# A change to a kernel

A Trainium2 kernel in raw Bass. Each change is traced through the code before it is run; then its result is given, and at the end why.

## The inputs

From the reference program:

~~~python
D_MODEL = 1024
BATCH = 1
SEQ = 1024
DEPTH = 1
N_META = 16
BLOCK = 128
SB_HEADS = 8
SB_HEAD_DIM = 64
SB_WIDTH = SB_HEADS * SB_HEAD_DIM
HG_HEADS = 4
HG_EXPAND = 128
HG_HEAD_DIM = 128
HG_F_WIDTH = HG_HEADS * HG_EXPAND
HG_WIDTH = HG_HEADS * HG_HEAD_DIM
MIX_WIDTH = SB_WIDTH + HG_WIDTH
IN_WIDTH = 3 * SB_WIDTH + 2 * HG_F_WIDTH + 2 * HG_WIDTH
D_FF = -(-8 * D_MODEL // (3 * 256)) * 256
RMS_EPS = 1e-6
kernel_name = "hymba_stickbreak_hgrn2_hybrid"
_drawn_inputs = setup_inputs
def setup_inputs(seed: int = 0) -> dict:
    key = jax.random.key(seed)
    ks = jax.random.split(key, 16)
    f32 = jnp.float32
    nrm = lambda k, shape, s: jax.random.normal(k, shape, f32) * s
    return {
        "x": nrm(ks[0], (BATCH, SEQ, D_MODEL), 1.0),
        "meta_tokens": nrm(ks[1], (N_META, D_MODEL), 1.0),
        "norm1_g": 1.0 + nrm(ks[2], (DEPTH, D_MODEL), 0.02),
        "w_in": nrm(ks[3], (DEPTH, D_MODEL, IN_WIDTH), D_MODEL ** -0.5),
        "sb_norm_g": 1.0 + nrm(ks[4], (DEPTH, SB_WIDTH), 0.02),
        "hg_norm_g": 1.0 + nrm(ks[5], (DEPTH, HG_WIDTH), 0.02),
        "hg_lb_logits": nrm(ks[6], (DEPTH + 1, HG_F_WIDTH), 0.5),
        "w_out": nrm(ks[7], (DEPTH, MIX_WIDTH, D_MODEL), MIX_WIDTH ** -0.5),
        "norm2_g": 1.0 + nrm(ks[8], (DEPTH, D_MODEL), 0.02),
        "w_gate": nrm(ks[9], (DEPTH, D_MODEL, D_FF), D_MODEL ** -0.5),
        "w_up": nrm(ks[10], (DEPTH, D_MODEL, D_FF), D_MODEL ** -0.5),
        "w_down": nrm(ks[11], (DEPTH, D_FF, D_MODEL), D_FF ** -0.5),
        "final_norm_g": 1.0 + nrm(ks[12], (D_MODEL,), 0.02),
    }
def setup_inputs(seed=0):
    import zlib
    import numpy as np
    out = dict(_drawn_inputs(seed))
    spreads = {}
    factors = {'sb_norm_g': 4.888, 'hg_norm_g': 7.726, 'norm2_g': 4.975, 'final_norm_g': 2.889}
    for name, (base, spread) in spreads.items():
        noise = np.random.default_rng([zlib.crc32(name.encode()), seed]).standard_normal(out[name].shape)
        drawn = base * np.exp(spread * noise) if base else spread * noise
        out[name] = __import__('jax').numpy.asarray(drawn.astype(out[name].dtype))
    for name, factor in factors.items():
        out[name] = (out[name] * factor).astype(out[name].dtype)
    return out
~~~

## The kernel

This version passes the check below. Parts that the changes do not touch are left out, as marked.

~~~python
import concourse.bass as bass
from concourse import mybir
from contextlib import ExitStack
F32 = mybir.dt.float32
F32R = mybir.dt.float32r
BF16 = mybir.dt.bfloat16
I32 = mybir.dt.int32
ALU = mybir.AluOpType
ACT = mybir.ActivationFunctionType
P = 128
D = 1024
SEQ = 1024
META = 16
L = SEQ + META
KT = D // P
TT = SEQ // P
# ... lines 17 to 28 left out
HALF = 512
UNIT = 4
LEVELS = [1, 2, 4, 8, 16, 32, 64]
class Signal:
    def __init__(self, sem, credit=0):
        self.sem, self.credit = sem, credit
    def done(self, n):
        return n + self.credit
# ... lines 37 to 40 left out
PIECES = []
# ... lines 42 to 45 left out
OFFSETS = {1: L - 272, 2: 512}
def place_of(n):
    _, b, lo, hi, _, _ = PIECES[n]
    off = OFFSETS.get(b, 0)
    return slice(off + lo, off + hi)
# ... lines 51 to 55 left out
PER_PAIR = len(PIECES) // 4
def key_tiles(lo, hi):
    tiles = [(META + P * j, j) for j in range(TT) if lo <= META + P * j < hi]
    return tiles + ([(0, TT)] if lo == 0 else [])
# ... lines 60 to 62 left out
HEAD_USES = ["a0", "a1", "a2", "b0", "b1", "b2", "bt0", "bt1", "bm", "q0", "q1", "g0", "g1"]
# ... lines 64 to 66 left out
THIRDS = [slice(0, 352), slice(352, 704), slice(704, L)]
FIRST_USES = ["a0", "b0", "a1", "b1", "a2", "b2"] + HEAD_USES[6:]
USES = [(j, u) for j in range(8) for u in (FIRST_USES if j == 0 else HEAD_USES if j < 4 else
                                 PAIR_USES if j == 4 else NEXT_USES if j == 5 else LATE_USES)]
USE = {ju: n for n, ju in enumerate(USES)}
# ... lines 72 to 87 left out
for _pair, _fill in enumerate((FIRST_FILL, LATER_FILL, LATER_FILL)):
    for _m, _parts in _fill.items():
        FILL.setdefault(_pair * PER_PAIR + _m, []).extend((5 + _pair, _part) for _part in _parts)
# ... lines 91 to 111 left out
def hybrid_layer(nc, x, meta, norm1_g, w_in, sb_g, hg_g, lb_logits, w_out, norm2_g,
# ... lines 113 to 121 left out
    with ctx:
        def sb(name, shape, dt=F32, stack=ctx):
            return stack.enter_context(nc.sbuf_tensor(name, shape, dt))
# ... lines 125 to 153 left out
        with ExitStack() as heads:
            mixed = sb("mixed", [P, KT, SEQ], stack=heads)
            bq = sb("bq", [P, 2, SEQ], stack=heads)
# ... lines 157 to 180 left out
            with ExitStack() as at:
                beta = sb("beta", [P, 2, 2, L], stack=at)
                probs = sb("probs", [P, 2, 2, L], stack=at)
                probs_t = sb("probs_t", [P, 2, HALF], stack=at)
# ... lines 185 to 240 left out
        def bank(n, w=HALF, rows=P):
            return ps[0:rows, n * HALF:n * HALF + w]
# ... lines 243 to 246 left out
        KEY_HALVES = [slice(0, P // 2), slice(P // 2, P)]
# ... lines 248 to 273 left out
        p_done, p_evac = signal("p_done"), signal("p_evac")
# ... lines 275 to 293 left out
        pt_first, pt_second = signal("pt_first"), signal("pt_second")
# ... lines 295 to 325 left out
        class Norm:
            def __init__(self, name, src, dst, square, a_hi, a_lo):
                self.a_hi, self.a_lo = a_hi, a_lo
                self.src, self.dst, self.square = src, dst, square
                self.summed, self.rooted = signal(name + "_summed"), signal(name + "_rooted")
                self.inverted, self.normed = signal(name + "_inverted"), signal(name + "_normed", 2)
                self.turned = signal(name + "_turned", 2)
                self.hi, self.lo = signal(name + "_hi"), signal(name + "_lo", 4)
            def cols(self, t, rows):
                return META_COLS if rows == META else bass.ts(t, P)
            def stats(self, act, t, s, rows=P):
                act.wait_ge(self.normed.sem, self.normed.free(t + 1))
                nc.scalar.activation(self.square[0:rows, s], self.src(t, s, rows), ACT.Square,
                                     accum_out=ssq[0:rows, s:s + 1]).then_inc(self.summed.sem, 1)
                act.wait_ge(self.summed.sem, self.summed.done(t + 1))
                nc.scalar.activation(std[0:rows, s:s + 1], ssq[0:rows, s:s + 1], ACT.Sqrt,
                                     scale=1.0 / D, bias=eps[0:rows]).then_inc(self.rooted.sem, 1)
            def high(self, act, t, s, rows=P):
                act.wait_ge(self.turned.sem, self.turned.done(t + 1))
                for b in range(2):
                    src = bank(2 * s + b).rearrange("p (k t) -> p k t", k=4)[:, :, 0:rows]
                    nc.scalar.activation(self.a_hi[:, 4 * b:4 * b + 4, self.cols(t, rows)], src, ACT.Copy)\
                        .then_inc(self.hi.sem, 1)
            def scale(self, dve, t, s, rows=P):
                dve.wait_ge(self.rooted.sem, self.rooted.done(t + 1))
                nc.vector.reciprocal(rstd[0:rows, s:s + 1], std[0:rows, s:s + 1]).then_inc(self.inverted.sem, 1)
                dve.wait_ge(self.inverted.sem, self.inverted.done(t + 1))
                dve.wait_ge(self.turned.sem, self.turned.free(t + 1))
                nc.vector.scalar_tensor_tensor(self.dst[0:rows, s], self.src(t, s, rows), rstd[0:rows, s:s + 1],
                                               gain[0:rows], ALU.mult, ALU.mult).then_inc(self.normed.sem, 1)
            def low(self, dve, t, s, rows=P):
                for b in range(2):
                    dve.wait_ge(self.hi.sem, self.hi.done(2 * t + b + 1))
                    src = bank(2 * s + b).rearrange("p (k t) -> p k t", k=4)[:, :, 0:rows]
                    c = self.cols(t, rows)
# ... lines 361 to 363 left out
            def transposes(self, pe, t, s, rows=P):
                pe.wait_ge(self.normed.sem, self.normed.done(t + 1))
                pe.wait_ge(self.lo.sem, self.lo.free(2 * t + 2))
                for k in range(KT):
                    last = nc.tensor.transpose(bank(2 * s + k // 4)[:, (k % 4) * P:(k % 4) * P + rows],
                                               self.dst[0:rows, s, k * P:(k + 1) * P], ident[0:rows, 0:rows])
                last.then_inc(self.turned.sem, 1)
        def rows_of(t):
            return P if t < TT else META
        n1 = Norm("n1", lambda t, s, rows: x_in[:, t, :] if t < TT else x_meta[:], x_norm, x_sq, act_hi, act_lo)
        def load_chunk(sp, name):
# ... lines 375 to 378 left out
            dst = w_raw[:].rearrange("p (k n) -> p k n", k=KT)
# ... lines 380 to 382 left out
            elif kind == "B" and j >= 4:
                parts = [(dst, w_in_v[:, :, SBQ + (j - 4) * P:SBQ + (j - 2) * P])]
            else:
                two = {"A": (HGF, HGI), "B": (HGQ, HGG)}[kind] if j < 4 else (SBK, SBV)
                parts = [(dst[:, :, b * P:(b + 1) * P], w_in_v[:, :, c + j % 4 * P:c + (j % 4 + 1) * P])
# ... lines 388 to 391 left out
        def copy_part(name, c):
            return nc.scalar.activation(slots[slot_of(name)][0][:, c], w_raw[:, c], ACT.Copy)
# ... lines 394 to 412 left out
        def bank_of(n):
            return (5, 7)[n % 2] if USES[n][0] < 5 else 7
        def project(pe, j, u, piece=None):
# ... lines 416 to 421 left out
            if not piece:
                back = 2 if USES[n][0] < 5 else 1
                if n >= back:
                    pe.wait_ge(p_evac.sem, p_evac.done(n - back + 1))
                    if j == 5 and u == "a0":
                        pe.wait_ge(p_evac.sem, p_evac.done(n))
# ... lines 428 to 441 left out
            elif kind == "bt":
                pe.wait_ge(p_evac.sem, p_evac.done(USE[j, "b2"] + 1))
# ... lines 444 to 450 left out
        def evacuate(act, j, u):
# ... lines 452 to 460 left out
            elif kind == "a":
                own = min(cols.stop, SEQ) - cols.start
                last = nc.scalar.activation(bf[:, par, META + cols.start:META + cols.start + own],
                                            bank(b, own), ACT.Copy)
                if own < w:
                    last = nc.scalar.activation(bf[:, par, 0:META], bank(b, w)[:, own:], ACT.Copy)
            elif kind in ("b", "bt"):
                last = nc.scalar.activation(bv[:, par, cols], bank(b, w), ACT.Copy)
            elif kind == "bm":
                last = nc.scalar.activation(bv_meta[0:META, par], bank(b, P, META), ACT.Copy)
            elif kind == "q":
                last = nc.scalar.activation(bq[:, par, cols], bank(b), ACT.Copy)
# ... lines 473 to 478 left out
            last.then_inc(p_evac.sem, 1)
        def right(ap, h):
            return ap.rearrange("p (b two j) -> p b two j", two=2, j=h)[:, :, 1, :]
        def unit_scores(pe, n):
# ... lines 483 to 495 left out
            for c in range(UNIT):
                cc = slice(half * HALF + c * P, half * HALF + (c + 1) * P)
                for rows in KEY_HALVES:
                    nc.tensor.matmul(bank(0)[rows, c * P:(c + 1) * P],
                                     bk[:, par, cc.start + rows.start:cc.start + rows.stop], bq[:, par, cc],
                                     start=True, stop=True)
            for l, h in enumerate(LEVELS):
                for c in range(UNIT):
# ... lines 504 to 506 left out
                    for rows in KEY_HALVES:
                        last = nc.tensor.matmul(bank(1 + l // 2)[rows, a:a + P // 2], keys[:, rows],
# ... lines 509 to 527 left out
        def unit_sums(pe, n):
            pe.wait_ge(h_square.sem, h_square.done(n + 1))
            for c in range(UNIT):
                for rows in QUARTERS:
                    last = nc.tensor.matmul(bank(4)[rows, 2 * P + c:2 * P + c + 1],
                                            (kd_nat, scores)[n % 2][:, c * P + rows.start:c * P + rows.stop],
# ... lines 534 to 590 left out
        def recurrence_scalar(act):
            def keys(n):
# ... lines 593 to 597 left out
                nc.scalar.activation(kd_nat[:], bank(6), ACT.Copy).then_inc(k_nat.sem, 1)
            def outputs(n):
# ... lines 600 to 603 left out
                nc.scalar.activation(mixed[:, MIX_HG + head, X_PARTS[half]], bank(0), ACT.Copy)\
# ... lines 605 to 611 left out
            for h in range(-1, HG_HEADS):
# ... lines 613 to 633 left out
                if j < HG_HEADS:
                    act.wait_ge(meta_turned.sem, meta_turned.done(j + 1))
                    nc.scalar.activation(meta_rows[:], bank(6, P, META), ACT.Copy).then_inc(meta_nat.sem, 1)
# ... lines 637 to 646 left out
        def tree_steps(dve, n):
            head, half = UNITS[n]
            cols = X_PARTS[half]
            q, f, k = bq[:, head % 2, cols], bf[:, head % 2, cols], bk[:, head % 2, cols]
# ... lines 651 to 684 left out
        def recurrence_vector(dve):
            def place(n):
# ... lines 687 to 705 left out
                for m, h in enumerate(LEVELS):
                    dst = right(scores[:], h)
                    src = masked[:, m * 2 * P:(m + 1) * 2 * P].rearrange("p (a j) -> p a j", j=h)
                    dve.wait_ge(placed.sem, placed.done(12 * n + 5 + m))
                    nc.vector.tensor_tensor(dst, dst, src, ALU.add).then_inc(placed.sem, 1)
# ... lines 711 to 720 left out
                                                   bank(6)[:, c * P:(c + 1) * P], ALU.mult, ALU.add)\
                        .then_inc(advanced.sem, 1)
                dve.wait_ge(advanced.sem, advanced.done(4 * n + 4))
            def invert(n):
                dve.wait_ge(h_root.sem, h_root.done(n + 1))
                c = slice(4 * (n % 2), 4 * (n % 2) + 4)
                nc.vector.reciprocal(inv[:, c], root[:, c]).then_inc(h_inv.sem, 1)
            def widen(n):
                dve.wait_ge(h_inv.sem, h_inv.done(n + 1))
                dve.wait_ge(h_sum.sem, h_sum.done(n + 1))
                dve.wait_ge(grown.sem, grown.done(n + 1 + (1 - n % 2)))
                c = slice(4 * (n % 2), 4 * (n % 2) + 4)
                nc.vector.tensor_copy((kd_nat, scores)[n % 2][:].rearrange("p (c t) -> p c t", c=UNIT),
                                      inv[:, c].unsqueeze(2).to_broadcast([P, UNIT, P])).then_inc(h_wide.sem, 1)
            def finish(n):
                head, half = UNITS[n]
                m = mixed[:, MIX_HG + head, X_PARTS[half]]
                dve.wait_ge(h_spread.sem, h_spread.done(n + 1))
                nc.vector.scalar_tensor_tensor(m, m, hgg[:, head:head + 1], bank(1 + n % 2), ALU.mult, ALU.mult)\
                    .then_inc(h_scaled.sem, 1)
                dve.wait_ge(h_scaled.sem, h_scaled.done(n + 1))
                nc.vector.tensor_tensor(m, m, gate_buf[head % 2][:, X_PARTS[half]], ALU.mult)\
                    .then_inc(h_mixed.sem, 1)
            def prepare(j):
                par = j % 2
                dve.wait_ge(p_evac.sem, p_evac.done(USE[j, "a2"] + 1))
                nc.vector.tensor_scalar(bf[:, par], bf[:, par], one_minus[:, j:j + 1], lower[:, j:j + 1],
                                        ALU.mult, ALU.add)
                nc.vector.tensor_scalar(bk[:, par], bk[:, par], one_minus[:, j:j + 1], None, ALU.mult)\
                    .then_inc(gates.sem, 1)
                dve.wait_ge(gates.sem, gates.done(j + 1))
                if j:
                    dve.wait_ge(meta_turned.sem, meta_turned.done(j))
                nc.vector.memset(meta_decay[:, META - 1:META], 1.0)
                nc.vector.tensor_tensor_scan(meta_decay[:, 0:META - 1][:, ::-1], bf[:, par, SEQ + 1:L][:, ::-1],
                                             ones[:, 0:META - 1], 1.0, ALU.mult, ALU.mult).then_inc(meta_k.sem, 1)
                dve.wait_ge(meta_k.sem, meta_k.done(2 * j + 1))
                nc.vector.tensor_tensor(meta_decay[:, META:], bk[:, par, SEQ:L], meta_decay[:, 0:META],
                                        ALU.mult).then_inc(meta_k.sem, 1)
                dve.wait_ge(p_evac.sem, p_evac.done(USE[j, "q1"] + 1))
                tree_steps(dve, 2 * j)
            dve.wait_ge(fills.sem, 1)
            for h in range(-1, HG_HEADS):
                j = h + 1
                if h >= 0:
                    low_chunk(dve, ("B", j))
                    place(2 * h)
                    tree_steps(dve, 2 * h + 1)
                    invert(2 * h)
                low_chunk(dve, ("A", j + 1))
                if h >= 0:
                    place(2 * h + 1)
                    widen(2 * h)
                if j < HG_HEADS:
                    prepare(j)
                    dve.wait_ge(meta_grown.sem, meta_grown.done(j + 1))
                    if j:
                        dve.wait_ge(o_done.sem, o_done.done(2 * j))
                    nc.vector.tensor_copy(state[:, 0], bank(6, P)).then_inc(started.sem, 1)
                if h >= 0:
                    invert(2 * h + 1)
                    widen(2 * h + 1)
                    finish(2 * h)
                for half in range(2):
                    if j < HG_HEADS:
                        n = USE[j, f"g{half}"]
                        g = gate_buf[j % 2][:, X_PARTS[half]]
                        dve.wait_ge(p_evac.sem, p_evac.done(n + 1))
                        nc.vector.tensor_tensor(g, g, bank(bank_of(n)), ALU.mult).then_inc(g_silu.sem, 1)
                if h >= 0:
                    if h == HG_HEADS - 1:
                        dve.wait_ge(g_silu.sem, g_silu.done(2 * HG_HEADS))
                    finish(2 * h + 1)
        NP = len(PIECES)
        SCALAR_COPIES = range(3 * PER_PAIR, NP - 2)
        def filling(n):
            for j, part in FILL.get(n, []):
                u, _, piece = part.partition(".")
                yield j, u, int(piece) if piece else None
        def tiles_of(n):
# ... lines 801 to 810 stand in the diff
                kv, w = pair % 2, hi - lo
                if b == 0:
                    pe.wait_ge(p_evac.sem, p_evac.done(USE[4 + pair, "q0" if pair else "q1"] + 1))
                if b == 4 and hi == width and pair:
                    pe.wait_ge(p_evac.sem, p_evac.done(USE[4 + pair, "q1"] + 1))
                if n >= 2:
                    pe.wait_ge(sig_done.sem, 2 * (n - 1))
                if n - 4 in SUMS_AT:
                    pe.wait_ge(s_root.sem, SUMS_AT[n - 4] + 1)
                if n - 2 in SUMS_AT:
                    head_norm_tensor(pe, SUMS_AT[n - 2], "sums", bank(n % 2)[:, HALF - 8:HALF])
                for q in QUARTERS:
                    for par in range(2):
                        rows = slice(64 * par, 64 * par + 64)
                        last = nc.tensor.matmul(bank(2 * par + n % 2, w)[q],
                                                bq[rows, kv, b * P + q.start:b * P + q.stop],
                                                bf[rows, kv, lo:hi], start=True, stop=hi < width)
                if hi == width:
                    for par in range(2):
                        last = nc.tensor.matmul(bank(2 * par + n % 2, w)[:, w - P:w], ident_bf[:], hidden_bf[:],
                                                start=False, stop=True)
# ... lines 832 to 844 stand in the diff
            def values(n):
                pair, b, lo, hi, width, _ = PIECES[n]
                tiles = tiles_of(n)
                pe.wait_ge(pt_first.sem, n + 1)
                pe.wait_ge(pt_second.sem, n + 1)
                e = 2 * pair + b // 4
                if hi == width and b % 4 == 0 and pair:
                    pe.wait_ge(p_evac.sem, p_evac.done(USE[4 + pair, "bt1" if b else "bm"] + 1))
                if hi == width and b % 4 == 0 and e:
                    pe.wait_ge(av_evac.sem, av_evac.done(e))
                for i, (_, t) in enumerate(tiles):
                    for par in range(2):
# ... lines 857 to 863 stand in the diff
            project(pe, HG_HEADS + 1, "q0")
            pe.wait_ge(h_mixed.sem, h_mixed.done(2 * HG_HEADS))
            score(0)
            score(1)
            for n in range(NP):
                if n + 2 < NP:
                    score(n + 2)
                if n in SPREAD_AT:
# ... lines 872 to 880 stand in the diff
                    project(pe, *f)
            values(NP - 1)
        def head_norm_tensor(pe, e, step, psum):
            if step == "sums":
                pe.wait_ge(s_square.sem, s_square.done(e + 1))
                for c in range(UNIT):
                    for rows in QUARTERS:
                        last = nc.tensor.matmul(psum[rows, 2 * c:2 * c + 2],
                                                squares[:, c * P + rows.start:c * P + rows.stop],
                                                ones_pair[:], start=True, stop=True)
                last.then_inc(s_sum.sem, 1)
            else:
                pe.wait_ge(s_wide.sem, s_wide.done(e + 1))
                for c in range(UNIT):
                    last = nc.tensor.transpose(psum[:, c * P:(c + 1) * P], spread[:, c * P:(c + 1) * P], ident[:])
                last.then_inc(s_spread.sem, 1)
        def kept_of(e):
            return kept[:, 8 * (e - 5):8 * (e - 5) + 8]
        WIDE = {5: spread, 6: squares, 7: probs_t[:, 0]}
        SPREAD_BANK = {5: 4, 6: 6, 7: 7}
        def last_norms_scalar(act):
            act.wait_ge(s_sum.sem, s_sum.done(8))
            nc.scalar.activation(kept_of(7), bank(7, 8), ACT.Sqrt, scale=1.0 / SB_DIM, bias=eps).then_inc(s_root.sem, 1)
            nc.scalar.activation(kept[:, 0:16], kept[:, 0:16], ACT.Sqrt, scale=1.0 / SB_DIM, bias=eps)\
                .then_inc(s_root.sem, 1)
        def last_norms_widen(dve):
            dve.wait_ge(s_root.sem, s_root.done(9))
            nc.vector.reciprocal(kept, kept).then_inc(s_inv.sem, 1)
            dve.wait_ge(s_inv.sem, s_inv.done(6))
            for e in LAST_HALVES:
                nc.vector.tensor_copy(WIDE[e].rearrange("p (c t) -> p c t", c=2 * UNIT),
                                      kept_of(e).unsqueeze(2).to_broadcast([P, 2 * UNIT, SB_DIM]))\
                    .then_inc(s_wide.sem, 1)
        def last_norms_tensor(pe):
            for n, e in enumerate(LAST_HALVES):
                pe.wait_ge(s_wide.sem, s_wide.done(5 + n + 1))
                for c in range(UNIT):
                    last = nc.tensor.transpose(bank(SPREAD_BANK[e])[:, c * P:(c + 1) * P],
                                               WIDE[e][:, c * P:(c + 1) * P], ident[:])
                last.then_inc(s_spread.sem, 1)
        def last_norms_finish(dve):
            dve.wait_ge(av_evac.sem, av_evac.done(8))
            for n, e in enumerate(LAST_HALVES):
                m = mixed[:, e // 2, X_PARTS[e % 2]]
                dve.wait_ge(s_spread.sem, s_spread.done(5 + n + 1))
                nc.vector.scalar_tensor_tensor(m, m, sbg[:, e // 2:e // 2 + 1], bank(SPREAD_BANK[e]),
                                               ALU.mult, ALU.mult).then_inc(s_mixed.sem, 1)
        def head_norm_scalar(act, e, psum):
            act.wait_ge(s_sum.sem, s_sum.done(e + 1))
            if e >= 5:
                nc.scalar.activation(kept_of(e), psum, ACT.Copy).then_inc(s_root.sem, 1)
                return
            if e:
                act.wait_ge(s_inv.sem, s_inv.done(e))
            nc.scalar.activation(root[:, 8:16], psum, ACT.Sqrt, scale=1.0 / SB_DIM, bias=eps)\
                .then_inc(s_root.sem, 1)
        def head_norm_widen(dve, e):
            dve.wait_ge(s_root.sem, s_root.done(e + 1))
            if e:
                dve.wait_ge(s_spread.sem, s_spread.done(e))
            nc.vector.reciprocal(inv[:, 8:16], root[:, 8:16]).then_inc(s_inv.sem, 1)
            dve.wait_ge(s_inv.sem, s_inv.done(e + 1))
            nc.vector.tensor_copy(spread.rearrange("p (c t) -> p c t", c=2 * UNIT),
                                  inv[:, 8:16].unsqueeze(2).to_broadcast([P, 2 * UNIT, SB_DIM]))\
                .then_inc(s_wide.sem, 1)
        def head_norm_finish(dve, e, psum):
            m = mixed[:, e // 2, X_PARTS[e % 2]]
            dve.wait_ge(s_spread.sem, s_spread.done(e + 1))
            dve.wait_ge(av_evac.sem, av_evac.done(e + 1))
            nc.vector.scalar_tensor_tensor(m, m, sbg[:, e // 2:e // 2 + 1], psum, ALU.mult, ALU.mult)\
                .then_inc(s_mixed.sem, 1)
        SPLITS = [(4 + t, half) for t in range(4) for half in range(2)] + \
            [(0, 0), (0, 1), (1, 0), (1, 1), (2, 0), (3, 0), (2, 1), (3, 1)]
        SPLIT_AT = {3 * PER_PAIR + 3 + i: SPLITS[2 * i:min(2 * i + 2, 13)] for i in range(7)}
        def split_scalar(act, t, half):
            if t < 4:
                e = 2 * t + half
                act.wait_ge(s_mixed.sem, s_mixed.done(e + 1 if e < 5 else 6 + LAST_HALVES.index(e)))
            act.wait_ge(p_done.sem, p_done.done(len(USES)))
            nc.scalar.activation(tok_hi[:, t, X_PARTS[half]], mixed[:, t, X_PARTS[half]], ACT.Copy)\
                .then_inc(m_hi.sem, 1)
        def split_vector(dve, t, half):
            dve.wait_ge(m_hi.sem, m_hi.done(SPLITS.index((t, half)) + 1))
            nc.vector.tensor_tensor(tok_lo[:, t, X_PARTS[half]], mixed[:, t, X_PARTS[half]],
                                    tok_hi[:, t, X_PARTS[half]].bitcast(F32), ALU.subtract).then_inc(m_lo.sem, 1)
        CHUNK_AT = {10: ("A", 6), PER_PAIR: ("B", 6), PER_PAIR + 13: ("A", 7), 2 * PER_PAIR + 13: ("O", 0)}
        def attention_scalar(act):
            def sigmoids(n):
                pair, b, lo, hi, width, buf = PIECES[n]
                w, cols = hi - lo, place_of(n)
                act.wait_ge(z_done.sem, z_done.done(n + 1))
                if last_user(n) is not None:
                    act.wait_ge(t_done.sem, t_done.done(2 * last_user(n) + 2))
                for par in range(2):
                    nc.scalar.activation(beta[:, par, buf, cols], bank(2 * par + n % 2, w), ACT.Sigmoid,
                                         scale=-SB_SCALE).then_inc(beta_done.sem, 1)
                for par in range(2):
                    nc.scalar.activation(probs[:, par, buf, cols], bank(2 * par + n % 2, w), ACT.Sigmoid,
                                         scale=SB_SCALE).then_inc(sig_done.sem, 1)
            def out_evac(e):
                act.wait_ge(av_done.sem, av_done.done(e + 1))
                if e:
                    act.wait_ge(s_sum.sem, s_sum.done(e))
                nc.scalar.activation(squares, bank(5), ACT.Square).then_inc(s_square.sem, 1)
                nc.scalar.activation(mixed[:, e // 2, X_PARTS[e % 2]], bank(5), ACT.Copy).then_inc(av_evac.sem, 1)
            def evacuate_filled(n):
                for j, u, piece in filling(n):
                    if piece != 0:
                        evacuate(act, j, u)
            evacuate(act, HG_HEADS + 1, "q0")
            act.wait_ge(h_mixed.sem, h_mixed.done(2 * HG_HEADS))
            sigmoids(0)
            sigmoids(1)
            for n in range(NP):
                if n + 2 < NP:
# ... lines 996 to 1004 stand in the diff
                if n - 1 in HALF_ENDS:
                    out_evac(HALF_ENDS.index(n - 1))
                for part in range(2):
                    if n - part in CHUNK_AT:
                        high_chunk(act, CHUNK_AT[n - part], None, part)
                for t, half in SPLIT_AT.get(n, []):
                    split_scalar(act, t, half)
            out_evac(7)
        def attention_vector(dve):
            def weigh(n):
                pair, b, lo, hi, width, buf = PIECES[n]
                a, z = place_of(n).start, place_of(n).stop
                for par in range(2):
                    c = beta[:, par, buf, a:z][:, ::-1]
                    dve.wait_ge(beta_done.sem, beta_done.done(2 * n + par + 1))
                    if hi == width:
                        begin = 1.0
                    else:
                        dve.wait_ge(scanned.sem, scanned.done(2 * (n - 1) + par + 1))
                        begin = beta[:, par, buf, z:z + 1]
                    nc.vector.tensor_tensor_scan(c, c, ones[:, 0:1].to_broadcast([P, hi - lo]),
                                                 begin, ALU.mult, ALU.mult).then_inc(scanned.sem, 1)
                end = z if hi < width else z - 1
                for par in range(2):
                    dve.wait_ge(scanned.sem, scanned.done(2 * n + par + 1))
                    dve.wait_ge(sig_done.sem, sig_done.done(2 * n + par + 1))
                    p_ = probs[:, par, buf, a:end]
                    nc.vector.tensor_tensor(p_, p_, beta[:, par, buf, a + 1:end + 1], ALU.mult)\
                        .then_inc(w_done.sem, 1)
            dve.wait_ge(h_mixed.sem, h_mixed.done(2 * HG_HEADS))
            weigh(0)
            weigh(1)
            for n in range(NP):
                w = len(tiles_of(n))
                if n in SPREAD_AT:
# ... lines 1040 to 1046 stand in the diff
                    weigh(n + 2)
                for part in range(2):
                    if n - 1 - part in CHUNK_AT:
                        low_chunk(dve, CHUNK_AT[n - 1 - part], part)
                for t, half in SPLIT_AT.get(n, []):
                    split_vector(dve, t, half)
        with nc.Block() as blk:
            @blk.sync
            def _(sp):
                for t in range(TT):
                    sp.dma_start(x_in[:, t], x2[t * P:(t + 1) * P, :]).then_inc(x_came[t].sem, 16)
                    if t == 3:
                        load_chunk(sp, ("A", 0))
                sp.dma_start(x_meta[:], meta).then_inc(x_came[TT].sem, 16)
                for name, _, _ in CHUNKS[1:]:
                    load_chunk(sp, name)
                load_chunk(sp, ("O", 2))
                load_chunk(sp, ("O", 3))
                def load_raw(n):
                    src = w_gate_v if n % 2 == 0 else w_up_v
                    sp.dma_start(raw[n % 2].rearrange("p (k n) -> p k n", k=KT),
                                 src[:, :, bass.ts(n // 2, CW)]).then_inc(raw_came[n % 2].sem, 16)
                def spill_h(t):
                    sp.wait_ge(o_add.sem, o_add.done(ADD_NO[t, 1] + 1))
                    sp.dma_start(h_spill[t * P:(t + 1) * P, :], h_res[:, t, :]).then_inc(x_came[t].sem, 16)
                def store_f(n):
                    j = n // 2
                    for i in (0, 3, 2, 1):
                        row, half = 2 * j + i // 2, i % 2
                        sp.wait_ge(weighed[i].sem, weighed[i].done(n + 1))
                        sp.dma_start(f_spill[row * P:(row + 1) * P, X_PARTS[half]], gated_unit(j, i))\
                            .then_inc(f_stored[4 * (j % 2) + i].sem, 16)
                def load_down(q):
                    half, f = q // FF_TILES, q % FF_TILES
                    if q >= 3:
                        sp.wait_ge(fd_lo.sem, fd_lo.done(q - 2))
                    sp.wait_ge(f_stored[4 * (f // 2 % 2) + 2 * (f % 2) + half].sem, 16 * (f // 4 + 1))
                    sp.dma_start(f_raw[q % 3], f_spill[f * P:(f + 1) * P, X_PARTS[half]])\
                        .then_inc(fd_came[q % 3].sem, 16)
                    if q >= 4:
                        sp.wait_ge(wd_lo.sem, wd_lo.done(q - 3))
                    sp.dma_start(down_raw[q % 4], w_down[0][f * P:(f + 1) * P, :]).then_inc(wd_came[q % 4].sem, 16)
                sp.wait_ge(w_low.sem, w_low.done(CHUNK_NO["O", 3] + 1))
                load_raw(0)
                for t in range(2):
                    spill_h(t)
                sp.wait_ge(n2_normed.sem, n2_normed.done(2))
                sp.wait_ge(x_came[0].sem, 32)
                sp.wait_ge(x_came[1].sem, 32)
                load_raw(1)
                for t in range(2, TT):
                    spill_h(t)
                for n in range(2, CHUNKS_GU):
                    sp.wait_ge(block_lo.sem, block_lo.done(LAST[n - 2] + 1))
                    load_raw(n)
                    if n % 2:
                        store_f(n - 2)
                sp.wait_ge(block_lo.sem, block_lo.done(LAST[CHUNKS_GU - 2] + 1))
                load_down(0)
                for w in weighed:
                    sp.wait_ge(w.sem, w.done(CHUNKS_GU - 1))
                load_down(1)
                sp.wait_ge(block_lo.sem, block_lo.done(len(PRODUCTS)))
                load_down(2)
                load_down(3)
                store_f(CHUNKS_GU - 1)
                def store_out(t):
                    sp.wait_ge(e_norm.sem, e_norm.done(t + 1))
                    sp.dma_start(out2[t * P:(t + 1) * P, :], out_stage[t % 2]).then_inc(stored[t % 2].sem, 16)
                for q in range(4, 2 * FF_TILES):
                    if q == FF_TILES + TAIL:
                        for t in range(4):
                            store_out(t)
                    load_down(q)
                for t in range(4, TT):
                    store_out(t)
                for st in stored:
                    sp.wait_ge(st.sem, 16 * TT // 2)
            @blk.gpsimd
            def _(pool):
# ... lines 1127 to 1131 left out
                with nc.allow_non_contiguous_dma(reason="a gain for each partition"):
                    for dst, src in ((sbg, sb_g[0]), (hgg, hg_g[0]), (logit0, lb_logits[0]), (logit1, lb_logits[1])):
                        pool.dma_start(dst, src.rearrange("(t p) -> p t", p=P)).then_inc(consts.sem, 16)
# ... lines 1135 to 1155 left out
                pool.wait_ge(n1.turned.sem, n1.turned.done(TT + 1))
# ... lines 1157 to 1173 left out
            def _(act):
# ... lines 1175 to 1206 left out
                high_chunk(act, ("O", 2), (t_done, 2 * NP))
                act.wait_ge(m_lo.sem, 16)
                high_chunk(act, ("O", 3), (t_done, 2 * NP))
                def block_high(m):
# ... lines 1211 to 1228 left out
                    nc.scalar.activation(ring(m)[0].rearrange("p (k n) -> p k n", k=UNIT), src, ACT.Copy)\
                        .then_inc(block_hi.sem, 1)
                def hold_p1(n):
# ... lines 1232 to 1234 left out
                    nc.scalar.activation(held[n % 2][0], bank(SETS[n % 2][0]), ACT.Copy).then_inc(p1_held.sem, 1)
                def hold_p5(n):
# ... lines 1237 to 1239 left out
                    nc.scalar.activation(held[n % 2][2], bank(SETS[n % 2][2]), ACT.Copy).then_inc(p5_held.sem, 1)
                def hold_u2(n):
# ... lines 1242 to 1244 left out
                    nc.scalar.activation(held[n % 2][1], bank(SETS[n % 2][0]), ACT.Copy).then_inc(u2_held.sem, 1)
# ... lines 1246 to 1269 left out
                def high(t):
# ... lines 1271 to 1273 left out
                    for b, k in enumerate((K0, K1)):
                        if b or t < UNIT:
                            nc.scalar.activation(tok_hi[:, k, t * P:(t + 1) * P],
                                                 bank(2 * (t % 2) + b).rearrange("p (k n) -> p k n", k=UNIT),
                                                 ACT.Copy).then_inc(y_high.sem, 1)
                        nc.scalar.activation(turned_rows(t)[:, X_PARTS[b]], bank(2 * (t % 2) + b), ACT.Copy)\
                            .then_inc(y_kept.sem, 1)
                def high_t1(t):
                    act.wait_ge(t1_ready.sem, t1_ready.done(t + 1))
                    late = slice(HALF + t * P, HALF + (t + 1) * P)
                    nc.scalar.activation(tok_hi[:, K0, late], Y11[:, t].rearrange("p (k n) -> p k n", k=UNIT),
                                         ACT.Copy).then_inc(t1_high.sem, 1)
                def high_t(src, hi_, ready, done, t):
                    act.wait_ge(ready.sem, ready.done(t + 1))
                    nc.scalar.activation(hi_[:, :, t * P:(t + 1) * P], src[:, t].rearrange("p (k n) -> p k n", k=UNIT),
                                         ACT.Copy).then_inc(done.sem, 1)
# ... lines 1290 to 1360 left out
                def f_high(q):
# ... lines 1362 to 1366 left out
                    nc.scalar.activation(ring(len(PRODUCTS) + q)[0], f_raw[q % 3], ACT.Copy).then_inc(fd_hi.sem, 1)
                def down_high(q):
# ... lines 1369 to 1375 left out
                    nc.scalar.activation(tok_hi[:, q % 8, :], down_raw[q % 4], ACT.Copy).then_inc(wd_hi.sem, 1)
# ... lines 1377 to 1721 left out
            def _(pe):
                pe.sem_inc(n1.turned.sem, 2)
                pe.wait_ge(filled.sem, 2)
                for step in (0, 1, 2, 3, "a0", 4, 5, "b0", 6, 7, "a1", 8, "b1", "a2", "b2"):
                    if isinstance(step, int):
                        n1.transposes(pe, step, step % 2, rows_of(step))
                    else:
                        tiles = min(TT + 1, -(-THIRDS[int(step[1])].stop // P))
                        pe.wait_ge(n1.lo.sem, n1.lo.done(2 * tiles))
# ... lines 1731 to 1759 left out
                pe.wait_ge(pt_first.sem, NP)
                pe.wait_ge(pt_second.sem, NP)
# ... lines 1762 to 1915 left out
~~~

## The check

Each version is built for the chip and then run in the instruction-level simulator with its race detector on. The run must end, and the outputs must be finite and agree with the reference within bounds. A version can fail by a data race, a semaphore race, a deadlock, NaN or inf, wrong values, a read of memory that it has not written, or a refusal by the build. The simulator fills memory that was never written with NaN and refuses most reads of bytes that still belong to an earlier tile. The race detector takes semaphore waits and drains, with what follows from them, as order. Queue order serves between TensorE's matmuls and transposes, except in the row-tile case below; on another engine it does not order a compute instruction's write after an earlier compute instruction's read, whatever the distance. It also counts as data races, when nothing orders them, two engines on one PSUM bank and 32-partition quadrant, reads included; two matmuls from different row tiles of one tiling mode into one bank and quadrant; and two Pool instructions in which different Q7 cores both read or both write the same 16 partitions, the cores being counted from each operand's start partition. A wait on an engine's compute instruction covers its earlier compute instructions. Most reads of SBUF or PSUM bytes last written under another tensor's name are refused, padding included.

## Change 1, to the kernel above

~~~diff
--- before.py
+++ after.py
@@ -801,10 +801,18 @@
             return key_tiles(PIECES[n][2], PIECES[n][3])
         FILLED_BY = {n: USE[last[-1][0], last[-1][1].partition(".")[0]]
                      for n in SPREAD_AT for last in [[f for m in range(n) for f in FILL.get(m, [])]] if last}
-        def turned(q, tiles=UNIT):
-            return bank(4 + 2 * q, tiles * P).rearrange("p (i h q) -> p i h q", h=2, q=P // 2)
-        def turned_to(q, tiles):
-            return probs_t[:, :, 0:tiles * P].rearrange("p h (i q) -> p i h q", q=P)[:, :, :, KEY_HALVES[q]]
+        ROTATED = 3 * PER_PAIR + 4
+        TURNED_BANKS = [4, 6, 7]
+        def turned_bank(n, q):
+            return TURNED_BANKS[(2 * (n - ROTATED) + q) % 3] if n >= ROTATED else 4 + 2 * q
+        def turned(n, q, tiles=UNIT):
+            return bank(turned_bank(n, q), tiles * P).rearrange("p (i h q) -> p i h q", h=2, q=P // 2)
+        def keys_of(n):
+            if n > ROTATED and (n - ROTATED) % 2:
+                return bq[:, 0].rearrange("p (h q) -> p h q", h=2)
+            return probs_t[:]
+        def turned_to(n, q, tiles):
+            return keys_of(n)[:, :, 0:tiles * P].rearrange("p h (i q) -> p i h q", q=P)[:, :, :, KEY_HALVES[q]]
         def attention_tensor(pe):
             def score(n):
                 pair, b, lo, hi, width, buf = PIECES[n]
@@ -832,13 +840,15 @@
                 last.then_inc(z_done.sem, 1)
             def turn(n):
                 buf, off = PIECES[n][5], OFFSETS.get(PIECES[n][1], 0)
+                if n == ROTATED:
+                    pe.wait_ge(p_evac.sem, p_evac.done(len(USES)))
                 if n:
                     pe.wait_ge(pt_first.sem, n)
-                    pe.wait_ge(pt_second.sem, n)
+                    pe.wait_ge(pt_second.sem, n - 1 if ROTATED < n < NP - 1 else n)
                 for par in range(2):
                     pe.wait_ge(w_done.sem, 2 * n + par + 1)
                     for i, (col, _) in enumerate(tiles_of(n)):
-                        last = [nc.tensor.transpose(turned(q)[:, i, par], probs[rows, par, buf, off + col:off + col + P],
+                        last = [nc.tensor.transpose(turned(n, q)[:, i, par], probs[rows, par, buf, off + col:off + col + P],
                                                     ident[rows, rows]) for q, rows in enumerate(KEY_HALVES)]
                 for ins in last:
                     ins.then_inc(t_done.sem, 1)
@@ -857,7 +867,7 @@
                         v = bv_meta[:, pair % 2, par * SB_DIM:(par + 1) * SB_DIM] if t == TT else \
                             bv[:, pair % 2, t * P + par * SB_DIM:t * P + (par + 1) * SB_DIM]
                         dst = ps[64 * par:64 * par + 64, 5 * HALF + (b % 4) * P:5 * HALF + (b % 4 + 1) * P]
-                        last = nc.tensor.matmul(dst, v, probs_t[:, par, i * P:(i + 1) * P],
+                        last = nc.tensor.matmul(dst, v, keys_of(n)[:, par, i * P:(i + 1) * P],
                                                 start=hi == width and i == 0, stop=lo == 0 and i == len(tiles) - 1)
                 if lo == 0 and b % 4 == 3:
                     last.then_inc(av_done.sem, 1)
@@ -872,9 +882,12 @@
                     if n in FILLED_BY:
                         pe.wait_ge(p_evac.sem, p_evac.done(FILLED_BY[n] + 1))
                     head_norm_tensor(pe, SPREAD_AT[n], "spread", bank(7))
+                if n > ROTATED:
+                    turn(n)
                 if n:
                     values(n - 1)
-                turn(n)
+                if n <= ROTATED:
+                    turn(n)
                 for f in filling(n):
                     if n in SPREAD_AT:
                         pe.wait_ge(s_mixed.sem, SPREAD_AT[n] + 1)
@@ -996,9 +1009,9 @@
                     sigmoids(n + 2)
                 w = len(tiles_of(n))
                 act.wait_ge(t_done.sem, t_done.done(2 * n + 2))
-                nc.scalar.activation(turned_to(0, w), turned(0, w), ACT.Copy).then_inc(pt_first.sem, 1)
+                nc.scalar.activation(turned_to(n, 0, w), turned(n, 0, w), ACT.Copy).then_inc(pt_first.sem, 1)
                 if n in SCALAR_COPIES:
-                    nc.scalar.activation(turned_to(1, w), turned(1, w), ACT.Copy).then_inc(pt_second.sem, 1)
+                    nc.scalar.activation(turned_to(n, 1, w), turned(n, 1, w), ACT.Copy).then_inc(pt_second.sem, 1)
                 if n in SUMS_AT:
                     head_norm_scalar(act, SUMS_AT[n], bank(n % 2)[:, HALF - 8:HALF])
                 evacuate_filled(n)
@@ -1040,7 +1053,7 @@
                     head_norm_finish(dve, SPREAD_AT[n], bank(7))
                 if n not in SCALAR_COPIES:
                     dve.wait_ge(t_done.sem, t_done.done(2 * n + 2))
-                    nc.vector.tensor_copy(turned_to(1, w), turned(1, w)).then_inc(pt_second.sem, 1)
+                    nc.vector.tensor_copy(turned_to(n, 1, w), turned(n, 1, w)).then_inc(pt_second.sem, 1)
                 if SUMS_AT.get(n - 1, 5) < 5:
                     head_norm_widen(dve, SUMS_AT[n - 1])
                 if n + 2 < NP:
~~~

### Trace

1. Hunks in order.
- Names: `ROTATED = 3 * PER_PAIR + 4`; `turned` now takes its PSUM bank from [4, 6, 7] in rotation; `keys_of` alternates `probs_t` with `bq[:, 0]`; `turned_to` follows it.
- `turn`: an added `p_evac` wait at `n == ROTATED`, the `pt_second` wait lowered to `n - 1` for `ROTATED < n < NP - 1`, and a new bank argument.
- `values`: the moving operand becomes `keys_of(n)`.
- The tensor loop: for `n > ROTATED`, `turn(n)` goes before `values(n - 1)`.
- Scalar copies: new arguments.
- Vector copy: new arguments.

2. Numbers. The lines that fill `PIECES` are left out, but a piece's scores must fit one bank (512 columns). Query block b needs META + 128(b+1) keys: 144, 272, 400, 528, 656, 784, 912, 1040. These take at least 1+1+1+2+2+2+2+3 = 14 pieces. `CHUNK_AT` uses `PER_PAIR + 13`, which agrees. With PER_PAIR = 14, NP = 56, ROTATED = 46, and SCALAR_COPIES = range(42, 54). Pieces 42 to 53 have both copies on ScalarE; 54 and 55 have the second copy on VectorE.

3. Does the bank rotation overwrite a bank still being read? Piece 46: indices 0, 1, banks 4 and 6. Piece 47: 2, 0, banks 7 and 4. Piece 48: 1, 2, banks 6 and 7. Piece 49: banks 4 and 6 again.
`turn(47)` waits pt_first >= 47, so bank 4's copy of piece 46 is finished; bank 6 may still be read, and it is not written. `turn(48)` writes 6, whose reader was the second copy of 46 (pt_second >= 47), and 7, whose reader was the first copy of 47 (pt_first >= 48). `turn(49)` writes 4 (second copy of 47, pt_second >= 48) and 6 (first copy of 48, pt_first >= 49). The three-piece cycle repeats, so the lowered wait suffices for the banks, as far as the counts mean what they say.

4. Does bank 7 still hold a projection at 47? `bank_of` gives 7 for late uses. `pe.wait_ge(p_evac.sem, p_evac.done(len(USES)))` at 46 waits for all evacuations. The line `SPREAD_BANK = {5: 4, 6: 6, 7: 7}` is used only by the last norms, after the tensor stream waits for NP copies on both counters. `SPREAD_AT` is left out, so the earlier spreads in bank 7 cannot be placed exactly.

5. Row tiles: the two key halves of one piece go to different banks. When bank 4 passes from rows 0–63 (piece 46) to rows 64–127 (piece 47), the ScalarE copy and the pt_first wait stand between, which is stronger than queue order.

6. Is `bq[:, 0]` free and legal? `bq` is [P, 2, SEQ]; the view is [P, 2, 512], the same shape as `probs_t`, and F32 by the default of `sb`. Pair 3 has kv = 1, so its scores read `bq[rows, 1]`; j = 7 likewise evacuates into parity 1. Pair 2's last scores of parity 0 precede `turn(47)` on TensorE, and the copy waits on t_done from that turn. The first new reader, `values(47)`, waits for both copies. Closed by `act.wait_ge(t_done.sem, t_done.done(2 * n + 2))`.

7. Can a copy overwrite keys that `values` still reads? Copy n writes the buffer that `values(n - 2)` read. `values(n - 2)` is issued in trip n - 1, before `turn(n)`, whose t_done the copy awaits. Piece 48 writes `probs_t` after `values(46)` in trip 47. Matmuls complete in program order by the Trainium skill's TensorE page, so this holds.

8. Deadlock? In trip 47, `turn(47)` needs, besides `w_done`, only copies of pieces up to 46, then `values(46)` needs no later copies. `out_evac(6)` in ScalarE's trip 47 needs `values(46)`, which does not depend on it; `values(47)` waits for that evacuation in trip 48. No cycle.

9. What does pt_second's count mean at the engine change? It is one counter raised by ScalarE up to piece 53 and by VectorE at 54 and 55. Trip 54 on TensorE now runs:
- `turn(54)`: pt_first >= 54, pt_second >= 53, w_done.
- `values(53)`: pt_first >= 54, `pe.wait_ge(pt_second.sem, n + 1)`, i.e. pt_second >= 54.
The value 53 covers second copies 0 to 52. The increment to 54 is intended to be ScalarE's second copy of 53. But `turn(54)` needs only ScalarE's first copy of 53; the second follows it in the queue and may be unfinished. After `turn(54)`, t_done releases VectorE's `nc.vector.tensor_copy(turned_to(n, 1, w), turned(n, 1, w)).then_inc(pt_second.sem, 1)` for piece 54.

10. Is VectorE held until ScalarE's second copy of 53 by another wait? `weigh(54)` and `weigh(55)` run in VectorE trips 52 and 53; they wait on sigmoids of pieces 54 and 55, which ScalarE issues in its trips 52 and 53 before the copies of 53. `split_vector` waits on m_hi, and would bring the order, but SPLIT_AT's keys are 45 to 51. CHUNK_AT's last key is 41. `head_norm_widen` is for e < 5 only; `SUMS_AT` and `SPREAD_AT` are left out, yet their e < 5 belong to pieces well before. On TensorE, `score(55)` needs sig_done 108, sigmoids through piece 53, issued in ScalarE trip 51. None covers the second copy of 53.

11. So at `values(53)` the wait for 54 can be met by ScalarE's copy of 53 or by VectorE's copy of 54. If VectorE's comes first, the matmul reads `bq[:, 0]` while ScalarE is still writing its second key half. Before the change `values(53)` preceded `turn(54)`, so VectorE's increment could not come before this wait passed.

12. The remaining case: `turn(55)` keeps the full wait, 55, meaning both 53 and 54, so its count is exact. `values(54)` also waits 55. The exception `n < NP - 1` covers that turn but not `values(53)`.

13. Ranking: the one fault is the ambiguous pt_second wait of `values(NP - 3)`, and the unordered read of `bq[:, 0]` is its consequence. In likely timing ScalarE's copy still comes first, so values would be right; a detector of order would refuse it. The forecast is a semaphore race, with a data race report on the same place as the alternative.

Verdict before the run: it fails with a semaphore race (chance of passing: 11 in 100).

### Result

The version failed with a semaphore race.

~~~text
SemaphoreRace: DVE (I-4339) increments semaphore 151:pt_second from 54 to 55 and is not ordered after PE (I-10929)'s wait for it >= 54, which can be met by Activation (I-1544) (incremented it to 54) and also by this update: on hardware the wait may pass after either.
~~~

## Trying a fix

Steps 9 to 11 found this: PE's `pt_second` wait for 54 is `values(53)`, Activation's update to 54 is the second copy of piece 53, and DVE's update to 55 is piece 54's. `turn(54)` must wait for 54 before releasing DVE, so the exception bound excludes it too.

~~~diff
--- before.py
+++ after.py
@@ -845,5 +845,5 @@
                 if n:
                     pe.wait_ge(pt_first.sem, n)
-                    pe.wait_ge(pt_second.sem, n - 1 if ROTATED < n < NP - 1 else n)
+                    pe.wait_ge(pt_second.sem, n - 1 if ROTATED < n < NP - 2 else n)
                 for par in range(2):
                     pe.wait_ge(w_done.sem, 2 * n + par + 1)
~~~

`turn(54)` now waits for `pt_second` at 54, and VectorE's piece-54 copy follows its `t_done`. That increment is therefore ordered after every increment `values(53)` counts, though not after that wait itself. ScalarE's second copy of 53 needs only `turn(53)` and `score(55)`, both already issued, so no deadlock arises. Pieces 47 to 53 keep the lowered wait with one engine counting. The remaining risk is a left-out user of `bq` memory near the end. Chance of passing: 87 in 100.

The patched version passed the check.

The pass confirms that the full wait at `turn(54)` removes the reported race; the patched version was not run on a chip. It cures the fault: `turn(54)` still precedes `values(53)` but gives up starting beside ScalarE's second copy of 53. The forecast's "needs only `turn(53)` and `score(55)`" is too narrow: `sigmoids(55)` may also wait for the turn of `last_user(55)`. The remark on other users of `bq` guessed at left-out lines.

## Why change 1 failed

An increment that a wait did not count is safe when it is ordered after that wait, or after all the increments that the wait counted. This is how the semaphore check judges a wait for at least a count. Before the change the first kind of order held, because `values(53)` was issued ahead of `turn(54)`. The patch supplies the second kind.

A chip could be harmed. The engines run independently by the Trainium skill's architecture page, so the matmul could read `bq[:, 0]` before its second key half, the `KEY_HALVES[1]` columns of each tile, is written; not run.

The trace in hindsight. The trace's forecast was right. Step 9 decided it, and steps 10 and 11 showed that no printed wait orders the two increments. Step 9's "raised by ScalarE up to piece 53" is false for pieces 0 to 41: `SCALAR_COPIES` starts at 42, so VectorE raises `pt_second` before that, and the counter changes engine twice. The first change, at 42, lies before `ROTATED`, where the waits and the order of `turn` and `values` are unchanged. Step 7's "Copy n writes the buffer that `values(n - 2)` read" does not hold at 47, where the copy first writes `bq[:, 0]` and `values(45)` read `probs_t`; this does no harm. The counts recompute: banks 4 and 6, then 7 and 4, then 6 and 7; `SPLIT_AT` keys 45 to 51; `score(55)` at 108. The message's 54 and 55 bear out NP = 56, which step 2 deduced without the left-out piece lines. Steps 4 and 10 leaned on the left-out `SPREAD_AT` and `SUMS_AT`. The pass settles, for the checker, the rotation over banks 4, 6 and 7 and the reuse of `bq[:, 0]`, both kept unchanged through piece 55. The patched version also keeps the early turn for pieces 47 to 55; only the lowered wait is limited, to 47 to 53. Step 13's remark on likely timing was a guess; not run. The unordered read that step 13 named as a consequence is closed as well, since `turn(54)` on the same TensorE stream now waits for that copy.

To carry over. When a change moves a producer's release ahead of a wait on a counter that two engines raise, check the piece where the raising engine switches: the wait's value must not be reachable by the new engine's increment while the old engine's is pending.
